# A change to a kernel

A Trainium2 kernel in raw Bass. Each change is traced through the code before it is run; then its result is given, and at the end why.

## The inputs

From the reference program:

~~~python
D_MODEL = 1024
BATCH = 1
SEQ = 256
DEPTH = 2
DEC_BATCH = 8
DEC_SEQ = 16
PAST_LEN = 128
CHUNK = 64
H_A = 4
DH_A = 64
H_B = 4
DK_B = 64
DV_B = 128
GATE_RANK = 16
GATE_TAU = 16.0
GLA_BLOCK = 64
H_C = 4
DH_C = 64
H_IDX = 4
D_IDX = 64
TOPK_MAX = 256
D_FF = 2816
SB_BLOCK = 128
DSA_BLOCK = 64
MACARON_W = 0.5
EPS = 1e-6
MIX_WIDTH = H_A * DH_A + H_B * DV_B + H_C * DH_C
IN_COLS = (H_A * DH_A, H_A * DH_A, H_A * DH_A,
           H_B * DK_B, H_B * DK_B, H_B * DV_B, H_B * DV_B, GATE_RANK,
           H_C * DH_C, DH_C, DH_C, H_IDX * D_IDX, D_IDX, H_IDX)
D_IN = sum(IN_COLS)
SPLIT_POINTS = tuple(int(v) for v in np.cumsum(IN_COLS)[:-1])
kernel_name = 'hybrid_stream_encoder_step'
_drawn_inputs = setup_inputs
def setup_inputs(seed: int = 0) -> dict:
    key = jax.random.key(seed)
    ks = jax.random.split(key, 24)
    nrm = lambda k, shape, s: jax.random.normal(k, shape, jnp.float32) * s
    return {
        'x_prompt': nrm(ks[0], (BATCH, SEQ, D_MODEL), 1.0),
        'x_sample': nrm(ks[1], (DEC_BATCH, DEC_SEQ, D_MODEL), 1.0),
        'cache_k_sb': nrm(ks[2], (DEPTH, DEC_BATCH, PAST_LEN, H_A, DH_A), 1.0),
        'cache_v_sb': nrm(ks[3], (DEPTH, DEC_BATCH, PAST_LEN, H_A, DH_A), 1.0),
        'cache_k_dsa': nrm(ks[4], (DEPTH, DEC_BATCH, PAST_LEN, DH_C), 1.0),
        'cache_v_dsa': nrm(ks[5], (DEPTH, DEC_BATCH, PAST_LEN, DH_C), 1.0),
        'cache_k_idx': nrm(ks[6], (DEPTH, DEC_BATCH, PAST_LEN, D_IDX), 1.0),
        'state_gla': nrm(ks[7], (DEPTH, DEC_BATCH, H_B, DK_B, DV_B), 0.5),
        'c_prompt': nrm(ks[8], (BATCH, D_MODEL), 1.0),
        'c_sample': nrm(ks[9], (DEC_BATCH, D_MODEL), 1.0),
        'w_ada': nrm(ks[10], (DEPTH, D_MODEL, 9 * D_MODEL), 0.5 * D_MODEL ** -0.5),
        'b_ada': nrm(ks[11], (DEPTH, 9 * D_MODEL), 0.01),
        'norm_gains': 1.0 + nrm(ks[12], (DEPTH, 6, D_MODEL), 0.05),
        'w_ffn1_in': nrm(ks[13], (DEPTH, D_MODEL, 2 * D_FF), D_MODEL ** -0.5),
        'w_ffn1_out': nrm(ks[14], (DEPTH, D_FF, D_MODEL), D_FF ** -0.5),
        'w_ffn2_in': nrm(ks[15], (DEPTH, D_MODEL, 2 * D_FF), D_MODEL ** -0.5),
        'w_ffn2_out': nrm(ks[16], (DEPTH, D_FF, D_MODEL), D_FF ** -0.5),
        'w_in': nrm(ks[17], (DEPTH, D_MODEL, D_IN), D_MODEL ** -0.5),
        'w_gla_gate': nrm(ks[18], (DEPTH, GATE_RANK, H_B * DK_B), GATE_RANK ** -0.5),
        'b_gla_gate': nrm(ks[19], (DEPTH, H_B * DK_B), 0.1),
        'gla_norm': 1.0 + nrm(ks[20], (DEPTH, H_B * DV_B), 0.05),
        'w_out': nrm(ks[21], (DEPTH, MIX_WIDTH, D_MODEL), MIX_WIDTH ** -0.5),
    }
def setup_inputs(seed=0):
    import zlib
    import numpy as np
    out = dict(_drawn_inputs(seed))
    spreads = {}
    factors = {}
    for name, (base, spread) in spreads.items():
        noise = np.random.default_rng([zlib.crc32(name.encode()), seed]).standard_normal(out[name].shape)
        drawn = base * np.exp(spread * noise) if base else spread * noise
        out[name] = __import__('jax').numpy.asarray(drawn.astype(out[name].dtype))
    for name, factor in factors.items():
        out[name] = (out[name] * factor).astype(out[name].dtype)
    return out
~~~

## The kernel

This version passes the check below. Parts that the changes do not touch are left out, as marked.

~~~python
from contextlib import ExitStack
import concourse.bass as bass
from concourse import mybir
ALU = mybir.AluOpType
ACT = mybir.ActivationFunctionType
F32 = mybir.dt.float32
F32R = mybir.dt.float32r
AX = mybir.AxisListType.X
P = 128
EPS = 1e-6
MACARON_W = 0.5
GATE_TAU = 16.0
# ... lines 13 to 18 left out
        self.sem = ctx.enter_context(nc.semaphore(name))
        self.per_layer, self.step, self.start, self.before = per_layer, step, start, before
    def credit(self, engine):
        engine.sem_inc(self.sem, self.start)
    def at(self, layer, n):
        return layer * (self.per_layer * self.step) + (n * self.step + (self.start + self.before * self.step))
def encoder_program(nc, T):
    x_prompt, x_sample = T["x_prompt"], T["x_sample"]
    _, SEQ, D = x_prompt.shape
    B, S, _ = x_sample.shape
    DEPTH, _, PAST, HA, DH = T["cache_k_sb"].shape
    HB, DK, DV = T["state_gla"].shape[2:]
# ... lines 31 to 37 left out
    NP, NS = SEQ, B * S
    N = NP + NS
    TT = N // P
    KD = D // P
    KF = FF // P
    CH = 64
    LP = 32
    NBP = NP // LP
    NK = PAST + 2 * S
    PAIRS = B // 2
# ... lines 48 to 52 left out
    NU = 24
# ... lines 54 to 58 left out
    TM_W = 128 * len(TM_TILES)
    U_F1IN, U_F1OUT = 0, KF
    U_WIN = U_F1OUT + KF // 2
    U_WOUT = U_WIN + NU // 2
    U_F2IN = U_WOUT + KD // 2
    U_F2OUT = U_F2IN + KF
    UNITS = U_F2OUT + KF // 2
    assert UNITS % 2 == 0
    WOUT_CHUNKS = (6, 0, 2, 4)
    TILES = (2, 0, 1)
# ... lines 69 to 71 left out
    ADA_BANK, ADA_BANK_B = 6, 7
# ... lines 73 to 97 left out
    with ExitStack() as ctx:
# ... lines 99 to 110 left out
        act_hi = place("act_hi", [P, KD, N], F32R)
        act_lo = place("act_lo", [P, KD, N], F32R)
# ... lines 113 to 128 left out
        ones_v = place("ones_v", [P, P])
# ... lines 130 to 139 left out
        ones_row = place("ones_row", [P, 256])
        mixing_at = cursor[0]
        rstd = place("rstd", [P, N])
        sq = place("sq", [P, 2, N])
        sumsq = place("sumsq", [P, N])
        scaled = place("scaled", [P, N])
# ... lines 146 to 152 left out
        def overlay(offset):
            at = [arena + offset]
            def put(name, shape, dt=F32):
                size = 4
                for n in shape[1:]:
                    size *= n
                t = nc.alloc_sbuf_tensor_at(name, shape, dt, offset=at[0])
                at[0] += (size + 31) // 32 * 32
                assert at[0] <= nc.sbuf_usable_end, (name, at[0] - nc.sbuf_usable_end)
                return t
            return put
        put = overlay(0)
# ... lines 165 to 170 left out
        put = overlay(KF * N * 4 * 2 + 3 * D * 4)
        square_out = put("square_out", [P, D])
        put = overlay(KF * N * 4)
        y = put("y", [P, KD, NP])
        put = overlay(0)
# ... lines 176 to 179 left out
        put = overlay(KF * N * 4)
# ... lines 181 to 185 left out
        put = overlay(0)
# ... lines 187 to 190 left out
        phase = NU * N * 4 + TT * TM_W * 4 + 2 * N * 4
        tile_at = lambda u: u * N * 4
        k_sb_raw = nc.alloc_sbuf_tensor_at("k_sb_raw", [P, B, 2 * P], F32, offset=stage_at)
        kc_raw = nc.alloc_sbuf_tensor_at("kc_raw", [P, B, 2, DH], F32, offset=stage_at + 8192)
        ki_raw = nc.alloc_sbuf_tensor_at("ki_raw", [P, B, 2, DH], F32, offset=stage_at + 12288)
        assert stage_end - stage_at == 16384
        put = overlay(phase)
        kcT = put("kcT", [P, B, P])
        kiT = put("kiT", [P, B, P])
        vc_past = put("vc_past", [P, B, 2, DH])
        qc_bd = put("qc_bd", [P, 2, B, 32])
        qi_bd = put("qi_bd", [P, 2, B, 32])
        vc_new = put("vc_new", [P, 2, DH])
        score_at = [phase + 4096 * 3 + 2048 * 2 + 512]
# ... lines 205 to 209 left out
        put = overlay(dsa_at)
        relu_p = put("relu_p", [P, 2, N])
        relu_s = put("relu_s", [P, PAIRS, NK])
        w_sel = scaled[:, 0:P]
        put = overlay(score_at[0])
# ... lines 215 to 219 left out
        gstate = nc.alloc_sbuf_tensor_at("gstate", [P, B, 2, DV], F32, offset=stage_at)
        put = overlay(phase)
        kaT = put("kaT", [P, 2, B, P])
        va_past = put("va_past", [P, B, 2 * P])
        put("apart", [P, 2, B, 32])
        rest = put("rest", [P, HA, N + 2])
        rest_s = put("rest_s", [P, PAIRS, NK + 1])
        last_std = put("last_std", [P, N])
        put = overlay(phase)
        sb_wT = put("sb_wT", [P, HA, N])
        sb_swT = put("sb_swT", [P, PAIRS, P])
        gstate_new = put("gstate_new", [P, B, 2, DV])
        put = overlay(tile_at(VA))
        keep_s = put("keep_s", [P, PAIRS, NK])
        sample_rows = keep_s[:].rearrange("p i k -> p (i k)")[:, 0:PAIRS * P]
        put = overlay(tile_at(VB))
        keep = put("keep", [P, HA, N])
        put = overlay(tile_at(QA))
        gla_out = put("gla_out", [P, HB, N])
        assert U_WOUT % 2 == 1
# ... lines 240 to 246 stand in the diff
        q_in = U[:, QI:QI + 2, :]
        q_dec = U[:, QB:QB + 4, :].rearrange("p (c e) n -> p c e n", e=2)
        decay = cumdecay
        put = overlay(tile_at(QC))
        states = put("states", [P, NBP, 2, DV])
        ps = ctx.enter_context(nc.psum_tensor("ps", [P, 8, 512], F32))
        def sig(name, per_layer, step=1, start=0, before=0):
            return Signal(ctx, nc, name, per_layer, step, start, before)
        sem = lambda name: ctx.enter_context(nc.semaphore(name))
# ... lines 256 to 271 left out
        unit_used = sig("unit_used", UNITS, start=2)
# ... lines 273 to 348 left out
        att_read = sig("att_read", 2)
        past_turned = sig("past_turned", 1)
        sample_rows_mm = sig("sample_rows_mm", 1)
        sample_rows_ready = sig("sample_rows_ready", 1)
        pv_mm = sig("pv_mm", 6)
        mix_hi = sig("mix_hi", 3)
        mix_lo = sig("mix_lo", 3)
# ... lines 356 to 367 left out
        att_mm = sig("att_mm", 2)
        att_ready = sig("att_ready", 2)
        kv_mm = sig("kv_mm", 2)
# ... lines 371 to 378 stand in the diff
        gla_hi = sig("gla_hi", HB)
        gla_lo = sig("gla_lo", HB)
        rows_stored = sig("rows_stored", 10, 16)
# ... lines 382 to 387 left out
            c, e = h // 2, h % 2
            return ps[:, 4 + 2 * c, e * NP:(e + 1) * NP], ps[:, 5 + 2 * c, e * NS:(e + 1) * NS]
        def sample_logits(i):
# ... lines 391 to 396 stand in the diff
        TM_BANK = (2, 3, 0, 2, 3, 0)
        def half_columns(slot):
            return w_ada_slot[slot][:].rearrange("p a n -> p (a n)").rearrange("p (k n) -> p k n", n=512)
        def per_seq(component):
            return mod[:, component, :, 1:NSEQ].unsqueeze(3).broadcast_to([P, KD, B, S])
        def wait_y(engine, l, nth, k):
            if k < TT - 1:
                engine.wait_ge(y_done.sem, y_done.at(l, nth * (TT - 1) + k + 1))
            else:
                engine.wait_ge(unit_used.sem, unit_used.at(l, (U_WIN, U_F2IN, UNITS)[nth]))
# ... lines 407 to 420 left out
        def _(sp):
# ... lines 422 to 442 left out
            for l in range(DEPTH):
# ... lines 444 to 488 left out
                for u, chunk in enumerate(WOUT_CHUNKS):
                    slot = (U_WOUT + u) % 2
                    slot_free(U_WOUT + u)
                    for half in range(2):
                        row = (chunk + half) * P
                        sp.dma_start(w_raw[slot][:, half * 1024:(half + 1) * 1024],
                                     T["w_out"][l, row:row + P, :]).then_inc(raw_landed[slot].sem, 16)
# ... lines 496 to 507 left out
        def _(pool):
# ... lines 509 to 552 left out
            for l in range(DEPTH):
# ... lines 554 to 586 left out
                def ada_gap(n, layer, components, u0):
# ... lines 588 to 591 left out
                    for k, units in ((3, 3), (4, 6), (5, 8), (6, 8)):
                        pool.wait_ge(unit_used.sem, unit_used.at(l, u0 + units))
# ... lines 594 to 629 left out
                pool.tensor_tensor(k_out, k_out, k, ALU.mult).then_inc(k_out_ready.sem, 1)
                pool.tensor_tensor(k_in[:], k_in[:], k, ALU.mult)
                pool.tensor_tensor(q_in, q_in, q, ALU.mult).then_inc(qk_ready.sem, 1)
# ... lines 633 to 660 left out
                pool.wait_ge(states_ready.sem, states_ready.at(l, NBP))
                pass_gate()
                for c in range(2):
                    pool.dma_start(T["new_gla_p"][l, 0, 2 * c:2 * c + 2].rearrange("h k v -> (h k) v"),
                                   states[:, NBP - 1, c, :]).then_inc(states_stored.sem, 16)
                for h in range(HB):
# ... lines 667 to 669 left out
                    pool.wait_ge(gla_copied.sem, gla_copied.at(l, h + 1))
                    pool.tensor_tensor(gla_out[:, h, :], gla_out[:, h, :], U[:, RB + h, :], ALU.mult).then_inc(gla_gated.sem, 1)
                pool.wait_ge(states_ready.sem, states_ready.at(l, NBP + 1))
# ... lines 673 to 678 left out
                pool.wait_ge(gla_gated.sem, gla_gated.at(l, HB))
                pool.wait_ge(gla_mm.sem, gla_mm.at(l, HB))
                pool.wait_ge(rows_stored.sem, rows_stored.at(l, 10))
                pool.wait_ge(states_stored.sem, states_stored.at(l, 4))
                pool.wait_ge(unit_used.sem, unit_used.at(l, U_WOUT + 2))
# ... lines 684 to 691 left out
        def _(act):
# ... lines 693 to 698 left out
            eps_col = small[:, 0:1]
            def sum_x(k):
                act.activation(square_out[:], x[:, TILES[k], :], ACT.Square, scale=float(D) ** -0.5, accum_out=st(k, X_SUM))
                act.drain()
                act.activation(st(k, X_STD), st(k, X_SUM), ACT.Sqrt, bias=eps_col).then_inc(x_std.sem, 1)
# ... lines 704 to 707 left out
            def ada_pair(n):
# ... lines 709 to 711 left out
                act.activation(ada_rows_b[:], ps[:, ADA_BANK_B, 0:256], ACT.Copy).then_inc(ada_rows_ready, 1)
# ... lines 713 to 721 left out
            for l in range(DEPTH):
                def split_hi(u, slot):
                    act.wait_ge(raw_landed[slot].sem, raw_landed[slot].at(l, 0) + (u // 2 + 1) * 32)
                    act.wait_ge(unit_used.sem, unit_used.at(l, 0) + (u - 1))
                    act.activation(w_hi[slot][:], w_raw[slot][:], ACT.Copy).then_inc(hi_ready.sem, 1)
                def split_first_hi(u, units_done):
                    act.wait_ge(raw_landed[u % 2].sem, raw_landed[u % 2].at(l, 0) + (u // 2 + 1) * 32)
                    act.wait_ge(unit_used.sem, unit_used.at(l, units_done))
                    act.activation(first_hi[:], w_raw[u % 2][:], ACT.Copy).then_inc(hi_ready.sem, 1)
                def split_hi_in_loop(j, u):
                    slot = u % 2
                    act.wait_ge(raw_landed[slot].sem, raw_landed[slot].at(l, 0) + (j * 16 + (u // 2 + 1) * 32))
                    act.wait_ge(unit_used.sem, unit_used.at(l, 0) + (j + (u - 1)))
                    act.activation(w_hi[slot][:], w_raw[slot][:], ACT.Copy).then_inc(hi_ready.sem, 1)
                def modulate(nth):
                    folded = ((FOLD_HEAD, FOLD_F2)[l], FOLD_F1[l], FOLD_GAP1[l])[nth]
                    act.wait_ge(gain_folded, folded)
                    for f in range(KD):
# ... lines 740 to 749 left out
                        act.activation(y[:, f, :], prompt_chunk(f), ACT.Identity, scale=scale, bias=shift).then_inc(y_ready.sem, 1)
# ... lines 751 to 754 left out
                def square_y_right(nth, k):
# ... lines 756 to 760 left out
                    act.activation(st(k, Y_STD), st(k, RIGHT_SUM), ACT.Sqrt, bias=st(k, LEFT_MEAN)).then_inc(y_std.sem, 1)
# ... lines 762 to 765 left out
                def square_x_right(nth, k):
# ... lines 767 to 771 left out
                    act.activation(st(k, X_STD), st(k, X_SUM), ACT.Sqrt, bias=st(k, X_LEFT_MEAN)).then_inc(x_std.sem, 1)
# ... lines 773 to 791 left out
                def hidden(u0, h0, j, s, copy_ada=None):
# ... lines 793 to 795 left out
                    act.wait_ge(unit_used.sem, unit_used.at(l, u0 + s + 1) + j)
                    act.wait_ge(hidden_ready.sem, hidden_ready.at(l, h0 + s - 1) + j)
# ... lines 798 to 825 left out
                def w_in_unit(n, meanwhile=None):
# ... lines 827 to 829 left out
                    act.wait_ge(unit_used.sem, unit_used.at(l, U_WIN + n + 1))
                    act.activation(U[:, WIN_TILES[n], :], ps[:, win_bank(n), 0:N], ACT.Copy).then_inc(u_even.sem, 1)
                def softplus():
# ... lines 833 to 838 left out
                    act.activation(cumdecay[:], cumdecay[:], ACT.Ln, bias=1.0).then_inc(softplus_ready.sem, 1)
# ... lines 840 to 861 left out
                def exponentials():
                    act.wait_ge(neg_max_ready.sem, neg_max_ready.at(l, 1))
                    for h in range(HA):
                        for t, cols in enumerate((slice(0, P), slice(P, N))):
                            ins = act.activation(dsa_w[:, h, cols], dsa_w[:, h, cols], ACT.Exp, scale=QSCALE,
                                                 bias=small[:, 8 + 4 * t + h:9 + 4 * t + h],
# ... lines 868 to 870 left out
                    for i in range(PAIRS):
                        ins = act.activation(dsa_sw[:, i, :], sample_logits(i), ACT.Exp, scale=QSCALE,
                                             bias=small[:, 16 + i:17 + i], accum_out=small[:, 32 + i:33 + i])
# ... lines 874 to 898 left out
                def copy_sample_values_and_rows():
                    act.wait_ge(pv_mm.sem, pv_mm.at(l, 3))
                    for h in range(2):
                        rows = slice(64 * h, 64 * h + 64)
# ... lines 903 to 910 left out
                def mix_prompts(c):
                    act.wait_ge(pv_mm.sem, pv_mm.at(l, 3 + c + 1))
                    act.activation(act_hi[:, c, 0:NP], ps[:, SB_PV_BANK + c, 0:NP], ACT.Copy).then_inc(mix_hi.sem, 1)
                def mix_samples():
                    act.wait_ge(pv_mm.sem, pv_mm.at(l, 6))
                    for h in range(2):
                        rows = slice(64 * h, 64 * h + 64)
                        ins = act.activation(act_hi[rows, 0:2, NP:N].rearrange("p c (b t) -> p c b t", t=S),
# ... lines 919 to 940 left out
                act.activation(act_hi[:, 6:8, :], dsa_out[:], ACT.Copy).then_inc(dsa_hi.sem, 1)
                for h in range(HA):
                    act.wait_ge(z_mm.sem, z_mm.at(l, 5 + h + 1))
# ... lines 944 to 954 stand in the diff
                def square_and_scale(h):
                    act.wait_ge(gla_mm.sem, gla_mm.at(l, h + 1))
                    prompt, sample = gla_banks(h)
                    act.activation(gla_sqs[h][:, 0:NP], prompt, ACT.Square)
                    act.activation(gla_sqs[h][:, NP:N], sample, ACT.Square).then_inc(gla_sq.sem, 1)
                    gain = params_t[:, 120 + h:121 + h]
                    act.activation(gla_out[:, h, 0:NP], prompt, ACT.Identity, scale=gain)
                    act.activation(gla_out[:, h, NP:N], sample, ACT.Identity, scale=gain).then_inc(gla_copied.sem, 1)
# ... lines 963 to 969 left out
                square_and_scale(3)
                mix_prompts(0)
                mix_prompts(1)
# ... lines 973 to 987 stand in the diff
                    act.wait_ge(gate_tr.sem, gate_tr.at(l, 2 + n + 1))
                    if n == 0:
                        act.wait_ge(gate_spread.sem, gate_spread.at(l, 2))
                    act.activation(gate_tok[:, n, :], ps[:, 6:8, :].rearrange("p a n -> p (a n)"), ACT.Copy).then_inc(gate_read.sem, 1)
                    if n == 0:
                        split_first_hi(U_F2IN, U_WOUT + 1)
# ... lines 994 to 1012 left out
        def _(dve):
# ... lines 1014 to 1022 left out
            def norm_x(k):
                dve.reciprocal(st(k, X_RSTD), st(k, X_STD))
                dve.drain()
                dve.tensor_scalar(own_tok[TILES[k]], x[:, TILES[k], :], st(k, X_RSTD), None, ALU.mult).then_inc(x_normed.sem, 1)
# ... lines 1027 to 1029 left out
            def ada(n, component, bias_at, bank=ADA_BANK_B):
                dve.wait_ge(ada_tr, n + 1)
                dst = mod[:, bass.ds(component, 1), :, :].rearrange("p a (q j) s -> p (a q) j s", j=2)
                bias = params_t[:, bass.ds(bias_at, 8)].rearrange("p (q j) -> p q j", j=2)
# ... lines 1034 to 1067 left out
            for l in range(DEPTH):
                def split_lo(g, slot):
                    dve.wait_ge(hi_ready.sem, hi_ready.at(l, 1) + g)
                    dve.tensor_tensor(w_lo[slot][:], w_raw[slot][:], w_hi[slot][:].bitcast(F32), ALU.subtract).then_inc(lo_ready.sem, 1)
# ... lines 1072 to 1134 left out
                def add_y(nth, k):
# ... lines 1136 to 1139 left out
                    for ready, cols in ((x_left_ready, slice(0, 512)), (x_ready, slice(512, 1024))):
                        dve.scalar_tensor_tensor(out=x[:, tile, cols], in0=own_tok[tile][:, cols], scalar=st(k, Y_RSTD),
                                                 in1=x[:, tile, cols], op0=ALU.mult, op1=ALU.add).then_inc(ready.sem, 1)
# ... lines 1143 to 1153 left out
                def normalise(k, normed, cols):
                    tile = TILES[k]
                    dve.tensor_scalar(own_tok[tile][:, cols], x[:, tile, cols], st(k, X_RSTD), None, ALU.mult).then_inc(normed.sem, 1)
# ... lines 1157 to 1187 left out
                def hidden(u0, h0, j, s):
                    split_lo(j + (u0 + s + 1), (u0 + s + 1) % 2)
                    dve.wait_ge(silu_ready.sem, silu_ready.at(l, h0 + s + 1) + j)
# ... lines 1191 to 1267 left out
                def w_in_unit(n, meanwhile=None):
# ... lines 1269 to 1271 left out
                    dve.wait_ge(unit_used.sem, unit_used.at(l, U_WIN + n + 1))
# ... lines 1273 to 1280 left out
                def mix_low_prompts(c):
                    dve.wait_ge(mix_hi.sem, mix_hi.at(l, c + 1))
                    dve.tensor_tensor(act_lo[:, c, 0:NP], ps[:, SB_PV_BANK + c, 0:NP], act_hi[:, c, 0:NP].bitcast(F32),
                                      ALU.subtract).then_inc(mix_lo.sem, 1)
                def mix_low_samples():
                    dve.wait_ge(mix_hi.sem, mix_hi.at(l, 3))
                    for h in range(2):
                        rows = slice(64 * h, 64 * h + 64)
                        v = lambda t: t[rows, 0:2, NP:N].rearrange("p c (b t) -> p c b t", t=S)
                        ins = dve.tensor_tensor(v(act_lo), sample_view(rows, h, SB_SAMPLE_BANK), v(act_hi).bitcast(F32), ALU.subtract)
                    ins.then_inc(mix_lo.sem, 1)
# ... lines 1292 to 1350 left out
                def select_own_weights():
                    prompt_rounds(5)
                    dve.wait_ge(wsel_mm.sem, wsel_mm.at(l, 1))
                    dve.tensor_tensor(w_sel[:].rearrange("p (i k) -> p i k", k=32), ps[:, 6, 0:P].rearrange("p (i k) -> p i k", k=32),
                                      own_step[:].unsqueeze(1).broadcast_to([P, PAIRS, 32]), ALU.mult).then_inc(wsel_ready.sem, 1)
# ... lines 1356 to 1361 left out
                def prompt_logits():
# ... lines 1363 to 1370 left out
                    dve.tensor_scalar(small[:, 8:16], small[:, 8:16], -QSCALE, None, ALU.mult).then_inc(neg_max_ready.sem, 1)
# ... lines 1372 to 1375 left out
                def prompt_weights():
# ... lines 1377 to 1379 left out
                    dve.tensor_scalar(small[:, 16:20], small[:, 16:20], -QSCALE, None, ALU.mult).then_inc(neg_max_ready.sem, 1)
# ... lines 1381 to 1389 left out
                def sample_weights():
# ... lines 1391 to 1393 left out
                    dve.tensor_tensor(dsa_sw[:], dsa_sw[:], small[:, 32:36].unsqueeze(2).broadcast_to([P, PAIRS, NK]),
                                      ALU.mult).then_inc(weights_ready.sem, 1)
# ... lines 1396 to 1421 left out
                dve.tensor_scalar(off[:], left[:], TAKEN_BELOW, LOGIT_OFF, ALU.is_gt, ALU.mult).then_inc(off_ready.sem, 1)
# ... lines 1423 to 1430 left out
                for kind in range(2):
                    dve.wait_ge(att_mm.sem, att_mm.at(l, kind + 1))
                    for e in range(2):
                        for t in ((0, 1), (2,))[kind]:
                            ins = dve.tensor_tensor(att_v[:, t, :, e, :],
                                                    ps[:, 4 + 2 * kind + e, t % 2 * 256:t % 2 * 256 + 256].rearrange("p (c n) -> p c n", n=P),
                                                    gla_mask[:, kind, :].unsqueeze(1).broadcast_to([P, 2, P]), ALU.mult)
                    ins.then_inc(att_ready.sem, 1)
                dve.wait_ge(kv_mm.sem, kv_mm.at(l, 1))
                for n in range(NBP):
                    for c in range(2):
# ... lines 1442 to 1444 left out
                        else:
                            end = LP * n + LP - 1
                            ins = dve.scalar_tensor_tensor(out=states[:, n, c, :], in0=states[:, n - 1, c, :],
                                                           scalar=decay[:, c, end:end + 1], in1=kv, op0=ALU.mult, op1=ALU.add)
                    ins.then_inc(states_ready.sem, 1)
# ... lines 1450 to 1453 left out
                for h in range(HA):
# ... lines 1455 to 1458 left out
                    for a, b, at in ((0, P, 0), (P, N, P + 1)):
                        dve.tensor_tensor_scan(rest[:, h, at:at + b - a][:, ::-1], keep[:, h, a:b][:, ::-1], ones_row[:, 0:b - a],
                                               1.0, ALU.mult, ALU.mult)
# ... lines 1462 to 1467 left out
                dve.drain()
                for i in range(PAIRS):
# ... lines 1470 to 1479 stand in the diff
                                      ALU.subtract).then_inc(gla_lo.sem, 1)
                dve.wait_ge(dsa_hi.sem, dsa_hi.at(l, 1))
# ... lines 1482 to 1491 stand in the diff
                        end = NP + S * b + S - 1
                        ins = dve.scalar_tensor_tensor(out=gstate_new[:, b, c, :], in0=gstate[:, b, c, :],
                                                       scalar=decay[:, c, end:end + 1],
# ... lines 1495 to 1506 stand in the diff
                dve.wait_ge(rows_stored.sem, rows_stored.at(l, 10))
                dve.wait_ge(states_stored.sem, states_stored.at(l, 4))
                spread_gate(1)
                split_lo(U_WOUT + 3, (U_WOUT + 3) % 2)
# ... lines 1511 to 1538 left out
        def _(pe):
            for never_zero in (unit_used, params_tr, kt_tr, gate_mm):
# ... lines 1541 to 1578 left out
            def ada_quarters(n, quarters, bank=ADA_BANK):
                for q in quarters:
                    ada_quarter(n, q, 16 * ada_loads(4 * n + q), ADA_SLOT[n][q], bank)
# ... lines 1582 to 1604 left out
            pe.transpose(ps[:, ADA_BANK_B, 0:P], ada_rows[:, 0:P], ident[:]).then_inc(left_tr, 1)
            shift_rows(2)
            def right_shift(f):
                if f == 1:
                    shift_rows(3)
                if f == 2:
                    pe.wait_ge(ada_rows_ready, 2)
                    pe.wait_ge(left_mod_ready, 1)
                    pe.transpose(ps[:, ADA_BANK_B, 0:P], ada_rows[:, P:2 * P], ident[:]).then_inc(ada_tr, 1)
            for l in range(DEPTH):
# ... lines 1615 to 1632 left out
                def hidden(u0, h0, norm, j, s, first=False, between=None):
                    split_ready(j + (u0 + s))
                    pe.wait_ge(hidden_ready.sem, hidden_ready.at(l, h0 + s - 1) + j)
                    hi, lo = (first_hi, first_lo) if first else (w_hi[(u0 + s) % 2], w_lo[(u0 + s) % 2])
                    column_tiles(IN_BANK[s % 2], hi, lo, (0, 1024), P, norm, between=between).then_inc(unit_used.sem, 1)
# ... lines 1638 to 1650 left out
                def tile_products(slot, tile, src_hi, src_lo, chunk, kc, first, last):
                    tok = slice(tile * P, (tile + 1) * P)
                    a, al = src_hi[:, chunk, tok], src_lo[:, chunk, tok]
                    cols = [slice(kc * 1024 + half * 512, kc * 1024 + half * 512 + 512) for half in range(2)]
                    for half in range(2):
                        pe.matmul(y_half(tile, half), a, w_hi[slot][:, cols[half]], start=first, stop=False)
                    for half in range(2):
                        pe.matmul(y_half(tile, half), al, w_hi[slot][:, cols[half]], start=False, stop=False)
                    for half in range(2):
                        m = pe.matmul(y_half(tile, half), a, w_lo[slot][:, cols[half]], start=False, stop=last)
                    return m
                def gates_to_tokens(nth, n):
                    if n == 0:
                        folded = ((FOLD_F1[0], FOLD_GAP3)[l], FOLD_F1[l], FOLD_GAP2[l])[nth]
                        pe.wait_ge(gain_folded, folded)
                    else:
                        pe.wait_ge(gate_read.sem, gate_read.at(l, 2 * nth + 1))
                        pe.wait_ge(gate_spread.sem, gate_spread.at(l, nth + 1))
                    for f in range(KD):
                        rows = mod[:, 3 * nth + 2, f, 0:1].broadcast_to([P, P]) if n == 0 else spare_tok[:, f * P:(f + 1) * P]
                        m = pe.transpose(ps[:, 6 + f // 4, (f % 4) * P:(f % 4 + 1) * P], rows, ident[:])
                    m.then_inc(gate_tr.sem, 1)
                def last_two(u, chunks, src_hi, src_lo, nth, ready, turn_gates=None):
                    def products(n, k):
                        for kc in range(2):
                            m = tile_products((u + n) % 2, TILES[k], src_hi, src_lo, chunks[n] + kc, kc, False, False)
                        return m
                    def last_products(k, halves=range(2)):
                        tok, slot = slice(TILES[k] * P, (TILES[k] + 1) * P), (u + 1) % 2
                        for half in halves:
                            out = y_half(TILES[k], half)
                            for kc in range(2):
                                a, al = src_hi[:, chunks[1] + kc, tok], src_lo[:, chunks[1] + kc, tok]
                                cols = slice(kc * 1024 + half * 512, kc * 1024 + half * 512 + 512)
                                pe.matmul(out, a, w_hi[slot][:, cols], start=False, stop=False)
                                pe.matmul(out, a, w_lo[slot][:, cols], start=False, stop=False)
                                m = pe.matmul(out, al, w_hi[slot][:, cols], start=False, stop=(kc == 1))
# ... lines 1688 to 1699 left out
                    products(0, 2).then_inc(unit_used.sem, 1)
                    last_products(1).then_inc(y_done.sem, 1)
                    if nth == 2 and l == LAST:
                        last_products(2).then_inc(unit_used.sem, 1)
# ... lines 1704 to 1708 left out
                    transpose_samples(banks, range(4))
                    pe.wait_ge(x_normed.sem, x_normed.at(l, TT * nth + 1))
                    transpose_samples(banks, range(4, KD)).then_inc(sample_tr.sem, 1)
# ... lines 1712 to 1717 stand in the diff
                    transpose_prompts(0, range(4, KD))
                    pe.wait_ge(x_left_normed.sem, x_left_normed.at(l, TT * nth + 3))
                    for g in range(4):
                        if g == 2:
# ... lines 1722 to 1728 stand in the diff
                        pe.wait_ge(hidden_ready.sem, hidden_ready.at(l, h0 + KF - 2 + n))
                        for kc in range(2):
                            m = tile_products(u0 % 2, tile, hid_hi, hid_lo, kc, kc, kc == 0, False)
                    m.then_inc(unit_used.sem, 1)
                    gates_to_tokens(nth, 0)
                    for u in range(1, units - 2):
                        split_ready(u0 + u)
                        for kc in range(2):
                            for tile in TILES:
                                m = tile_products((u0 + u) % 2, tile, hid_hi, hid_lo, 2 * u + kc, kc, False, False)
                        m.then_inc(unit_used.sem, 1)
                    gates_to_tokens(nth, 1)
# ... lines 1741 to 1769 left out
                def w_in_unit(n, midway=None):
# ... lines 1771 to 1777 left out
                    column_tiles(win_bank(n), hi, lo, (0, P), 256, 1, midway).then_inc(unit_used.sem, 1)
# ... lines 1779 to 1949 left out
                def key_values(banks, tile, halves):
                    for half in range(2):
                        for c in range(2):
                            for e in range(2):
                                for g in range(4):
                                    rows = slice(32 * g, 32 * g + 32)
                                    at = (half * 2 + c) * P
                                    m = pe.matmul(ps[64 * e:64 * e + 64, banks + g, at:at + P],
                                                  k_rows[rows, halves + half, P * c + 64 * e:P * c + 64 * e + 64],
                                                  TM[rows, tile(half), TM_VB + (2 * c + e) * P:TM_VB + (2 * c + e + 1) * P], start=True, stop=True)
                    m.then_inc(kv_mm.sem, 1)
# ... lines 1961 to 1963 left out
                key_values(0, lambda half: half, 0)
# ... lines 1965 to 1975 left out
                for c in range(2):
# ... lines 1977 to 1984 left out
                    for b in range(B):
                        out = ps[:, 5 + 2 * c, 0:2 * NS].rearrange("p (e n) -> p e n", e=2)[:, :, S * b:S * b + S]
                        m = pe.matmul(out, gstate[:, b, c, :], q_dec[:, c, :, NP + S * b:NP + S * b + S],
                                      start=False, stop=(b == B - 1), skip_group_check=True)
                    m.then_inc(att_read.sem, 1)
                pe.wait_ge(states_ready.sem, states_ready.at(l, NBP))
# ... lines 1991 to 1993 left out
                def add_states(c):
                    for n in range(1, NBP):
                        out = ps[:, 4 + 2 * c, :].rearrange("p (e n) -> p e n", e=2)[:, :, LP * n:LP * n + LP]
                        m = pe.matmul(out, states[:, n - 1, c, :], q_dec[:, c, :, LP * n:LP * n + LP],
                                      start=False, stop=(n == NBP - 1), skip_group_check=True)
                    m.then_inc(gla_mm.sem, 2)
# ... lines 2000 to 2008 stand in the diff
                    for i in range(PAIRS):
                        for b2 in range(2):
                            for c in range(2):
                                at = 64 * b2 + 32 * c
                                m = pe.matmul(ps[at:at + 32, 0, i * P:(i + 1) * P], sb_swT[:, i, at:at + 32],
                                              va_past[:, 2 * i + b2, P * c:P * c + P], start=True, stop=True)
                    m.then_inc(sample_rows_mm.sem, 1)
                def new_values_and_turn():
                    pe.wait_ge(wt_ready.sem, wt_ready.at(l, 5))
                    for c in range(2):
                        new_w = snT.rearrange("p i (b2 r) -> p (i b2) r", b2=2)[:, :, 32 * c:32 * c + 32]
                        out = ps[:, SB_SAMPLE_BANK, :].rearrange("p (b r) -> p b r", b=B)[:, :, 32 * c:32 * c + 32]
                        pe.matmul(out, TM[:, 2, TM_VA + P * c:TM_VA + P * c + P], new_w, start=(c == 0), stop=False,
                                  skip_group_check=True)
                    pe.wait_ge(sample_rows_ready.sem, sample_rows_ready.at(l, 1))
                    for i in range(PAIRS):
                        m = pe.matmul(ps[:, SB_SAMPLE_BANK, i * P:(i + 1) * P], sample_rows[:, i * P:(i + 1) * P], ident[:],
                                      start=False, stop=(i == PAIRS - 1), skip_group_check=True)
                    m.then_inc(pv_mm.sem, 1)
# ... lines 2028 to 2030 left out
                add_states(1)
                pe.wait_ge(keep_ready.sem, keep_ready.at(l, 5))
# ... lines 2033 to 2068 stand in the diff
                if l < LAST:
                    for g in range(len(LOOP_F2)):
                        four_hidden(U_F2IN, KF, 2, 4 * g, lambda qs: ada_quarters(N_F2 + g, qs), N_F2 + g,
# ... lines 2072 to 2110 left out
~~~

## The check

Each version is built for the chip and then run in the instruction-level simulator with its race detector on. The run must end, and the outputs must be finite and agree with the reference within bounds. A version can fail by a data race, a semaphore race, a deadlock, NaN or inf, wrong values, a read of memory that it has not written, or a refusal by the build. The simulator fills memory that was never written with NaN and refuses most reads of bytes that still belong to an earlier tile.

## Change 1, to the kernel above

~~~diff
--- before.py
+++ after.py
@@ -240,7 +240,6 @@
         att = nc.alloc_sbuf_tensor_at("att", [P, TT, HB * P], F32, offset=w_split_at[0])
         first_sqs = nc.alloc_sbuf_tensor_at("first_sqs", [P, 2, N], F32, offset=w_split_at[1])
         gla_sqs = [first_sqs[:, 0, :], first_sqs[:, 1, :], kc_dup[:], ki_dup[:]]
-        gla_stds = [rstd[:], sumsq[:], scaled[:], last_std[:]]
         put = overlay(phase - 2 * N * 4)
         k_in = put("k_in", [P, 2, N])
         k_out = U[:, QC:QC + 2, :]
@@ -371,8 +370,10 @@
         states_ready = sig("states_ready", NBP + 1)
         gla_mm = sig("gla_mm", HB)
         gla_sq = sig("gla_sq", HB)
-        gla_mean_mm = sig("gla_mean_mm", HB)
-        gla_std = sig("gla_std", HB)
+        gla_mean_mm = sig("gla_mean_mm", 1)
+        gla_std = sig("gla_std", 1)
+        gla_inverse = sig("gla_inverse", 1)
+        gla_spread = sig("gla_spread", HB)
         gla_copied = sig("gla_copied", HB)
         gla_gated = sig("gla_gated", HB)
         gla_f32 = sig("gla_f32", HB)
@@ -391,6 +392,7 @@
             return ps[:, 4 + i, 0:NK]
         SAMPLE_BANKS, SAMPLE_BANKS_F2 = (4, 5), (4, 7)
         DSA_PV_BANK, SB_PV_BANK = 5, 2
+        GLA_STD_BANK = 6
         DSA_SAMPLE_BANK, SB_SAMPLE_BANK = 4, 1
         SB_TURN_BANK = (2, 3, 0, 1)
         KA_BANK = (2, 3, 0, 1)
@@ -944,11 +946,11 @@
                     act.activation(keep[:, h, :], ps[:, 4 + h, 0:N], ACT.Sigmoid, scale=-QSCALE).then_inc(keep_ready.sem, 1)
                 act.wait_ge(u_odd.sem, u_odd.at(l, NU // 2))
                 act.activation(U[:, RB:RB + 4, :], U[:, RB:RB + 4, :], ACT.Silu).then_inc(silu_r_ready.sem, 1)
-                act.wait_ge(att_read.sem, att_read.at(l, 2))
-                split_hi(U_WOUT + 1, (U_WOUT + 1) % 2)
                 act.wait_ge(z_mm.sem, z_mm.at(l, 10))
                 act.activation(keep_s[:, 0:3, :], ps[:, 0, 0:3 * NK].rearrange("p (i k) -> p i k", k=NK), ACT.Sigmoid, scale=-QSCALE)
                 act.activation(keep_s[:, 3, :], ps[:, 1, 0:NK], ACT.Sigmoid, scale=-QSCALE).then_inc(keep_ready.sem, 1)
+                act.wait_ge(att_read.sem, att_read.at(l, 2))
+                split_hi(U_WOUT + 1, (U_WOUT + 1) % 2)
                 def copy_turned(h):
                     act.wait_ge(wt_tr.sem, wt_tr.at(l, h + 1))
                     act.activation(sb_wT[:, h, :], ps[:, SB_TURN_BANK[h], 0:N], ACT.Copy).then_inc(wt_ready.sem, 1)
@@ -973,15 +975,13 @@
                 act.wait_ge(wt_tr.sem, wt_tr.at(l, 5))
                 act.activation(sb_swT[:], ps[:, 0, :].rearrange("p (i r) -> p i r", r=P), ACT.Copy).then_inc(past_turned.sem, 1)
                 new_weights(1, wt_ready)
-                for h in range(HB):
-                    act.wait_ge(gla_mean_mm.sem, gla_mean_mm.at(l, h + 1))
-                    act.activation(gla_stds[h], ps[:, 4 + h, 0:N], ACT.Sqrt, bias=eps_col).then_inc(gla_std.sem, 1)
                 mix_samples()
+                act.wait_ge(gla_mean_mm.sem, gla_mean_mm.at(l, 1))
+                act.activation(last_std[:], ps[:, GLA_STD_BANK, 0:N], ACT.Sqrt, bias=eps_col).then_inc(gla_std.sem, 1)
+                split_hi(U_WOUT + 2, (U_WOUT + 2) % 2)
                 for h in range(HB):
                     act.wait_ge(gla_f32.sem, gla_f32.at(l, h + 1))
                     act.activation(act_hi[:, 2 + h, :], gla_out[:, h, :], ACT.Copy).then_inc(gla_hi.sem, 1)
-                    if h == 1:
-                        split_hi(U_WOUT + 2, (U_WOUT + 2) % 2)
                 split_hi(U_WOUT + 3, (U_WOUT + 3) % 2)
                 act.wait_ge(gla_lo.sem, gla_lo.at(l, HB))
                 for n in range(2):
@@ -1470,10 +1470,6 @@
                     dve.tensor_tensor_scan(rest_s[:, i, 0:NK][:, ::-1], keep_s[:, i, :][:, ::-1], ones_row[:, 0:NK], 1.0, ALU.mult, ALU.mult)
                 dve.drain()
                 dve.tensor_tensor(keep_s[:], rest_s[:, :, 1:NK + 1], rest_s[:, :, 0:NK], ALU.subtract).then_inc(weights_ready.sem, 1)
-                def invert_gla_std(h):
-                    dve.wait_ge(gla_std.sem, gla_std.at(l, h + 1))
-                    dve.reciprocal(gla_stds[h], gla_stds[h])
-                    dve.drain()
                 def gla_low(h):
                     dve.wait_ge(gla_hi.sem, gla_hi.at(l, h + 1))
                     dve.tensor_tensor(act_lo[:, 2 + h, :], gla_out[:, h, :], act_hi[:, 2 + h, :].bitcast(F32),
@@ -1482,10 +1478,6 @@
                 dve.tensor_tensor(act_lo[:, 6:8, :], dsa_out[:], act_hi[:, 6:8, :].bitcast(F32), ALU.subtract).then_inc(dsa_lo.sem, 1)
                 mix_low_prompts(0)
                 mix_low_prompts(1)
-                split_lo(U_WOUT + 1, (U_WOUT + 1) % 2)
-                dve.wait_ge(sample_rows_mm.sem, sample_rows_mm.at(l, 1))
-                dve.tensor_copy(sample_rows, ps[:, 0, :]).then_inc(sample_rows_ready.sem, 1)
-                mix_low_samples()
                 dve.wait_ge(kv_mm.sem, kv_mm.at(l, 2))
                 for b in range(B):
                     for c in range(2):
@@ -1495,12 +1487,18 @@
                                                        in1=ps[:, 4 + b // 2, (b % 2 * 2 + c) * P:(b % 2 * 2 + c + 1) * P],
                                                        op0=ALU.mult, op1=ALU.add)
                 ins.then_inc(states_ready.sem, 1)
+                dve.wait_ge(sample_rows_mm.sem, sample_rows_mm.at(l, 1))
+                dve.tensor_copy(sample_rows, ps[:, 0, :]).then_inc(sample_rows_ready.sem, 1)
+                mix_low_samples()
+                split_lo(U_WOUT + 1, (U_WOUT + 1) % 2)
+                dve.wait_ge(gla_std.sem, gla_std.at(l, 1))
+                dve.reciprocal(last_std[:], last_std[:]).then_inc(gla_inverse.sem, 1)
                 for h in range(HB):
-                    invert_gla_std(h)
                     if h == 2:
                         split_lo(U_WOUT + 2, (U_WOUT + 2) % 2)
                     dve.wait_ge(gla_gated.sem, gla_gated.at(l, h + 1))
-                    dve.tensor_tensor(gla_out[:, h, :], gla_out[:, h, :], gla_stds[h], ALU.mult).then_inc(gla_f32.sem, 1)
+                    dve.wait_ge(gla_spread.sem, gla_spread.at(l, h + 1))
+                    dve.tensor_tensor(gla_out[:, h, :], gla_out[:, h, :], ps[:, 6 + h % 2, 0:N], ALU.mult).then_inc(gla_f32.sem, 1)
                     if h >= 1:
                         gla_low(h - 1)
                 gla_low(HB - 1)
@@ -1712,6 +1710,8 @@
                     last_products(2, (1,)).then_inc(unit_used.sem, 1)
                     n = (N_GAP1[l], N_GAP2[l], N_GAP3)[nth]
                     ada_quarters(n, range(4))
+                    if nth != 1:
+                        ada_quarters(n + 1, (0,), ADA_BANK_B)
                     pe.wait_ge(x_left_normed.sem, x_left_normed.at(l, TT * nth + 2))
                     transpose_prompts(0, range(4))
                     pe.wait_ge(x_normed.sem, x_normed.at(l, TT * nth + 2))
@@ -1722,7 +1722,7 @@
                             pe.wait_ge(x_normed.sem, x_normed.at(l, TT * nth + 3))
                         transpose_prompts(1, (2 * g, 2 * g + 1)).then_inc(prompt_tr.sem, 1)
                     if nth != 1:
-                        ada_quarters(n + 1, range(4), ADA_BANK_B)
+                        ada_quarters(n + 1, range(1, 4), ADA_BANK_B)
                 def proj_out(u0, units, h0, nth):
                     split_ready(u0)
                     for n, tile in enumerate((1, 2, 0)):
@@ -2000,9 +2000,16 @@
                 def sb_prompt_values(c):
                     pe.wait_ge(wt_ready.sem, wt_ready.at(l, 2 * c + 2))
                     prompt_values(sb_wT, SB_PV_BANK, c, lambda t, h: TM[:, t, TM_VA + 64 * h:TM_VA + 64 * h + 64])
-                def gla_mean(h):
-                    pe.wait_ge(gla_copied.sem, gla_copied.at(l, h // 2 * 2 + 2))
-                    pe.matmul(ps[:, 4 + h, 0:N], ones_v[:], gla_sqs[h], start=True, stop=True).then_inc(gla_mean_mm.sem, 1)
+                def gla_means():
+                    for h in range(HB):
+                        rows = slice(32 * h, 32 * h + 32)
+                        m = pe.matmul(ps[rows, GLA_STD_BANK, 0:N], ones_v[:, rows], gla_sqs[h], start=True, stop=True)
+                    m.then_inc(gla_mean_mm.sem, 1)
+                def spread_inverse(h0):
+                    for h in range(h0, h0 + 2):
+                        row = slice(32 * h, 32 * h + 1)
+                        pe.matmul(ps[:, 6 + h % 2, 0:N], ones_row[row, 0:P], last_std[row, :], start=True, stop=True
+                                  ).then_inc(gla_spread.sem, 1)
                 def past_value_rows():
                     pe.wait_ge(past_turned.sem, past_turned.at(l, 1))
                     pe.wait_ge(v_cache_landed[1].sem, v_cache_landed[1].at(l, 1))
@@ -2033,36 +2040,41 @@
                 turn_weights(2)
                 sb_prompt_values(0)
                 turn_weights(3)
-                gla_mean(0)
-                gla_mean(1)
                 sb_prompt_values(1)
-                gla_mean(2)
+                pe.wait_ge(gla_copied.sem, gla_copied.at(l, HB))
+                key_values(4, lambda half: 2, 2)
                 pe.wait_ge(weights_ready.sem, weights_ready.at(l, 10))
                 for i in range(PAIRS):
                     pe.transpose(ps[:, 0, i * P:(i + 1) * P], keep_s[:, i, 0:PAST], ident[:])
                 turn_new_weights(keep_s, 1, wt_tr)
-                gla_mean(3)
-                past_value_rows()
-                new_values_and_turn()
-                pe.wait_ge(gla_std.sem, gla_std.at(l, HB))
-                key_values(4, lambda half: 2, 2)
+                def dsa_part(tile):
+                    for kc in range(2):
+                        m = tile_products(U_WOUT % 2, tile, act_hi, act_lo, WOUT_CHUNKS[0] + kc, kc, kc == 0, False)
+                    return m
                 split_ready(U_WOUT)
                 pe.wait_ge(dsa_lo.sem, dsa_lo.at(l, 1))
                 pe.wait_ge(mix_lo.sem, mix_lo.at(l, 2))
-                for tile in (0, 1, 2):
-                    if tile == 1:
-                        pe.wait_ge(mix_lo.sem, mix_lo.at(l, 3))
-                    if tile == 2:
-                        pe.wait_ge(states_ready.sem, states_ready.at(l, NBP + 1))
-                    for kc in range(2):
-                        m = tile_products(U_WOUT % 2, tile, act_hi, act_lo, WOUT_CHUNKS[0] + kc, kc, kc == 0, False)
-                m.then_inc(unit_used.sem, 1)
-                gates_to_tokens(1, 0)
+                dsa_part(0)
+                past_value_rows()
+                new_values_and_turn()
+                pe.wait_ge(states_ready.sem, states_ready.at(l, NBP + 1))
+                dsa_part(2)
+                gla_means()
+                pe.wait_ge(mix_lo.sem, mix_lo.at(l, 3))
+                dsa_part(1).then_inc(unit_used.sem, 1)
                 split_ready(U_WOUT + 1)
                 for kc in range(2):
                     for tile in TILES:
                         m = tile_products((U_WOUT + 1) % 2, tile, act_hi, act_lo, WOUT_CHUNKS[1] + kc, kc, False, False)
+                        if kc == 0 and tile == TILES[1]:
+                            pe.wait_ge(gla_inverse.sem, gla_inverse.at(l, 1))
+                            spread_inverse(0)
+                        if kc == 1 and tile == TILES[0]:
+                            pe.wait_ge(gla_f32.sem, gla_f32.at(l, 2))
+                            spread_inverse(2)
                 m.then_inc(unit_used.sem, 1)
+                pe.wait_ge(gla_f32.sem, gla_f32.at(l, HB))
+                gates_to_tokens(1, 0)
                 def gla_ready(n):
                     pe.wait_ge(gla_lo.sem, gla_lo.at(l, WOUT_CHUNKS[2 + n]))
                 last_two(U_WOUT + 2, WOUT_CHUNKS[2:4], act_hi, act_lo, 1, gla_ready, lambda: gates_to_tokens(1, 1))
~~~

### Trace

1. Hunks in order.
- Allocation: the list `gla_stds` goes; `last_std` stays at `overlay(phase)`.
- Semaphores: `gla_mean_mm` and `gla_std` drop from HB to 1 per layer; `gla_inverse` (1) and `gla_spread` (HB) are new.
- `GLA_STD_BANK = 6`.
- ACT: `split_hi(U_WOUT + 1)` moves behind the sample sigmoids. Four Sqrt calls become one into `last_std`, after `mix_samples()`. `split_hi(U_WOUT + 2)` moves ahead of the `gla_hi` loop.
- DVE: `invert_gla_std` goes. The `gstate_new` loop now stands before the wait on `sample_rows_mm`; `split_lo(U_WOUT + 1)` comes later. One reciprocal, then the multiply reads banks 6 and 7.
- PE, ADA: quarter 0 of n+1 is issued earlier, into bank 7.
- PE, GLA: `gla_means` and `spread_inverse` replace `gla_mean`.
- PE, order: `key_values(4, ...)` moves ahead of `past_value_rows`; W_out unit 0 is split as tiles 0, 2, 1; `gates_to_tokens(1, 0)` moves after unit 1.

2. Sizes: N = 384, B = 8, PAIRS = 4, NK = 160, HA = 4. From `overlay(phase)`, in bytes per partition: `kaT` 2*8*128*4 = 8192, at 0..8192. `va_past` 8*256*4 = 8192, at 8192..16384. `apart` 2048, to 18432. `rest` 4*386*4 = 6176, to 24608. `rest_s` 4*161*4 = 2576, padded to 2592, to 27200. `last_std` 27200..28736. The second `overlay(phase)`: `sb_wT` 6144, `sb_swT` 2048 to 8192, `gstate_new` 8*2*128*4 = 8192, at 8192..16384. So `gstate_new` and `va_past` are the same bytes, and `last_std` is clear of both.

3. ACT order. `split_hi(U_WOUT + 1)` keeps its place among the splits: U_WOUT+1, +2, +3. Could it block the sigmoids PE needs? It now follows them, and `att_read` 2 comes from earlier PE work. The split of U_WOUT+2 needs `unit_used.at(l, 0) + (U_WOUT + 1)`, met by `dsa_part(1).then_inc(unit_used.sem, 1)`. That needs `mix_lo` 3, from `mix_low_samples`, which needs `mix_hi` 3 from `mix_samples()`, earlier on ACT. It closes.

4. Does the mean chain deadlock? PE `gla_means` follows `states_ready` NBP+1, from DVE after `kv_mm` 2. That comes from `key_values(4, ...)`, which stands early on PE behind `gla_copied` HB from `square_and_scale(3)`. ACT then waits for `gla_mean_mm` 1 and raises `gla_std`; DVE inverts and raises `gla_inverse`; PE waits for it inside unit U_WOUT+1. DVE reaches the reciprocal after `split_lo(U_WOUT + 1)`, whose source ACT has already split. No cycle.

5. Spread: `spread_inverse(0)` writes bank 6 for h=0 and bank 7 for h=1, raising `gla_spread` to 1 and 2. DVE reads each bank after its own count. For h=2, 3 PE first waits for `gla_f32` 2, so both readers are done. DVE at h=1 calls `gla_low(0)` only after incrementing `gla_f32` to 2. At h=2 `split_lo(U_WOUT + 2)` waits for a split ACT makes after PE's `dsa_part(1)`. No cycle. Operands: K=1 on partitions 0, 32, 64, 96, both inputs on the same row, outputs of 384 fp32 in one bank. `gla_means` puts 32 equal rows in each quadrant of bank 6, each quadrant with its own start, so no quadrant clears another's bits. The DVE multiply has only one PSUM input. These close.

6. Bank 6 turnover: ACT's Sqrt reads it, then DVE's reciprocal waits for `gla_std`, then PE waits for `gla_inverse` before overwriting. `gates_to_tokens(1, 0)` into banks 6 and 7 follows `gla_f32` HB. Closed.

7. `key_values(4, ...)` writes banks 4 to 7 after `gla_copied` HB, when ACT has read the GLA outputs. `gla_means` writes bank 6 after `states_ready` NBP+1, when DVE has read them. Closed.

8. Now the moved DVE loop. Before the change DVE ran `dve.wait_ge(sample_rows_mm.sem, ...at(l, 1))` and only afterwards wrote `gstate_new`. Who now orders that write against reads of `va_past`? The read is in `past_value_rows`: `va_past[:, 2 * i + b2, P * c:P * c + P]` as moving operand, ending in `m.then_inc(sample_rows_mm.sem, 1)`.
- New DVE order: `mix_low_prompts(1)`; `dve.wait_ge(kv_mm.sem, kv_mm.at(l, 2))`; 16 writes `out=gstate_new[:, b, c, :]`; then the wait on `sample_rows_mm`.
- New PE order: `key_values(4, ...)` (raises `kv_mm` to 2), the keep_s transposes, `turn_new_weights`, the waits of `split_ready`, `dsa_lo` and `mix_lo` 2, `dsa_part(0)`, and then `past_value_rows()`.

9. By hand: DVE b=0, c=0 writes phase bytes 8192..8704; PE i=0, b2=0, c=0 reads `va_past[:, 0, 0:128]`, 8192..8704. Middle, b=4, c=1: write at 8192+4096+512 = 12800; read i=2, b2=0, c=1 also at 12800. Last, b=7, c=1: both 15872..16384. Every slice is shared.

10. Does another wait close it? `kv_mm` 2 is raised before the PE reads are issued. `dsa_lo` and `mix_lo` 2 come from DVE instructions before the loop, so neither holds the loop back. `past_turned` comes from ACT copying after `wt_tr` 5 and says nothing to DVE. `v_cache_landed[1]` orders the load before PE only. PE's wait for `states_ready` NBP+1 stands after `past_value_rows`. Neither direction is ordered. The Trainium skill's architecture overview treats engines as independent unless a semaphore stands between them. DVE can start on `kv_mm` 2 while PE still has four transposes, the new-weight turn and twelve wide products to do, so the values would probably be overwritten too.

11. Remaining places. `dsa_part(0)` runs before bank 0 (`past_value_rows`) and bank 1 (`new_values_and_turn`) are used; the map `y_half` is left out, but the old waits fit tile 1 on banks 0 and 1, tile 2 on 4 and 5, tile 0 on 2 and 3. The new order keeps `mix_lo` 3 before tile 1 and `states_ready` before tile 2. The earlier ADA quarter in bank 7 depends on slot waits and readers left out; nothing printed decides it.

12. Weighing: the new GLA mean path closes on counts and banks, and no deadlock appears. The certain fault is `gstate_new` written by DVE over `va_past` with no order against PE's reads, on every schedule and already in layer 0. Stale or replaced values would follow, but the detector should name the unordered pair first. The forecast is a data race.

Verdict before the run: it fails with a data race (chance of passing: 3 in 100).

### Result

The version failed with a data race.

~~~text
RaceCondition: Single-core race (core 0)
WRITE(gstate_new_137) without proper synchronization with prior op WRITE(va_past_130) that updates v_cache_landed1 to 16, but this WRITE only waited on v_cache_landed1 >= 0. The prior op is SDMA packets on SWDGE queue 0 (qPoolDynamic) engines 0,1,2,3,4,5,6,7,8,9,10,11,12,13,14,15 (#42 on engine 0).
Prior Instruction I-942 :  PL DMACopy out=[dt.float32@va_past_130_set:[[2048, 128], [256, 8], [1, 256]]] in=[dt.float32@in_cache_v_sb_dram_set:[[256, 128], [32768, 8], [1, 256]]] queue=qPoolDynamic mode=Copy oob_is_err=True cce_op=AluOpType.bypass single_packet=False ant_dge_precooked=False  update:S[v_cache_landed1]+=16
Current Instruction I-3359 : DVE TensorScalarPtr wait:S[kv_mm]>=2 out=[dt.float32@gstate_new_137_set:[[2048, 128], [1, 128]]] in=[dt.float32@gstate_128_set:[[2048, 128], [1, 128]], dt.float32@cumdecay_83_set+271:[[768, 128], [1, 1]], dt.float32@ps_set+2048:[[4096, 128], [1, 128]]] op0=AluOpType.mult reverse0=False op1=AluOpType.add reverse1=False apply_transpose=False is_tensor_scalar_addr=False is_scalar_tensor_tensor=True is_tensor_tensor_scan=False negate_second_output=False 
~~~

## Trying a fix

Steps 8 to 10 found it: I-3359 writes `gstate_new_137` after only `kv_mm` 2; I-942's load of `va_past_130` reaches DVE solely through `sample_rows_mm`. That wait must precede the loop. Likely the same slip: `split_lo(U_WOUT + 1)` now precedes `gla_means`, still reading `first_sqs`; `gla_std` orders it.

~~~diff
--- before.py
+++ after.py
@@ -1479,4 +1479,6 @@
                 mix_low_prompts(0)
                 mix_low_prompts(1)
+                dve.wait_ge(sample_rows_mm.sem, sample_rows_mm.at(l, 1))
+                dve.tensor_copy(sample_rows, ps[:, 0, :]).then_inc(sample_rows_ready.sem, 1)
                 dve.wait_ge(kv_mm.sem, kv_mm.at(l, 2))
                 for b in range(B):
@@ -1488,9 +1490,7 @@
                                                        op0=ALU.mult, op1=ALU.add)
                 ins.then_inc(states_ready.sem, 1)
-                dve.wait_ge(sample_rows_mm.sem, sample_rows_mm.at(l, 1))
-                dve.tensor_copy(sample_rows, ps[:, 0, :]).then_inc(sample_rows_ready.sem, 1)
                 mix_low_samples()
+                dve.wait_ge(gla_std.sem, gla_std.at(l, 1))
                 split_lo(U_WOUT + 1, (U_WOUT + 1) % 2)
-                dve.wait_ge(gla_std.sem, gla_std.at(l, 1))
                 dve.reciprocal(last_std[:], last_std[:]).then_inc(gla_inverse.sem, 1)
                 for h in range(HB):
~~~

PE reaches `past_value_rows` from DVE work before the loop, so the earlier wait adds no cycle, and its count covers both the load and the reads. `gla_std` needs `gla_means`, which stands before `split_ready(U_WOUT + 1)`, so that move closes too. Counts and space stay equal. The remaining risk is a hidden fault in the earlier ADA quarter in bank 7, or in buffers whose placement is left out. Chance of passing: 80 in 100.

The patched version passed the check.

The race is gone; the patched version was not run on a chip. It cures the fault, giving up the state loop's overlap with `past_value_rows`. "solely through `sample_rows_mm`" and "must precede the loop" are false: `mix_hi` 3 in `mix_low_samples` carries the order too, and separate bytes would do. "now precedes `gla_means`" is false as well: in change 1 no wait orders the two, so either may come first. The `split_lo` move guesses at left-out lines, was not tested alone, and also waits for ACT's Sqrt.

## Why change 1 failed

In the passing kernel the wait on `sample_rows_mm` protected the state loop, because PE raises that semaphore only after `pe.wait_ge(v_cache_landed[1].sem, ...)` and its reads of `va_past`.

The rule, from the message and the code, is that a DVE write over shared bytes must follow the old tile's DMA load and its reads on another engine through a chain of waits.

A chip would be exposed (not run): the architecture page of the Trainium skill says engines are ordered only by semaphores, so PE could multiply by new state values in place of cached values.

The trace in hindsight. The forecast was right. Steps 8 to 10 decided it. The message names the DMA write of `va_past` rather than PE's reads; step 10 had noted that `v_cache_landed[1]` orders the load before PE only. Step 12's "Stale or replaced values would follow" goes too far: without an order wrong values can follow, and the message reports only the race.

The trace did not follow a likely second fault: `split_lo(U_WOUT + 1)` follows `pv_mm` 6 but not `gla_means`, and `first_sqs` at `w_split_at[1]` may share `w_lo[0]`; its definition is left out. The patched version waits for `gla_std` there, which follows `gla_mean_mm`, but its pass does not show that the fault was real. Step 11 rested on left-out lines for `y_half` and the ADA quarter.

To carry over. When a write into an overlaid buffer moves ahead of a wait, check whether that wait also carried the order after the old tile's DMA load and its last reads on another engine. When a read moves later, as with `gla_means`, check the next writer of its bytes in the same way.
